# A change to a kernel

A Trainium2 kernel in raw Bass. Each change is traced through the code before it is run; then its result is given, and at the end why.

## The inputs

From the reference program:

~~~python
D_MODEL = 2048
BATCH = 1
SEQ = 512
DEPTH = 2
N_EVEN = (DEPTH + 1) // 2
N_ODD = DEPTH // 2
RMS_EPS = 1e-6
DA_HEADS = 8
DA_QK_DIM = 64
DA_V_DIM = 2 * DA_QK_DIM
DA_WIDTH = DA_HEADS * DA_V_DIM
DA_QK_WIDTH = DA_HEADS * 2 * DA_QK_DIM
DA_QBLOCK = 128
GD_HEADS = 8
GD_DK = 128
GD_DV = 128
GD_WIDTH = GD_HEADS * GD_DV
GD_QKV = 2 * GD_HEADS * GD_DK + GD_WIDTH
GD_CONV = 4
GD_CHUNK = 64
EVEN_MIX = DA_WIDTH + GD_WIDTH
EV_A_END = 2 * DA_QK_WIDTH + 2 * DA_WIDTH
EV_SPLITS = (DA_QK_WIDTH, 2 * DA_QK_WIDTH, 2 * DA_QK_WIDTH + DA_WIDTH, EV_A_END, EV_A_END + GD_QKV, EV_A_END + GD_QKV + GD_WIDTH, EV_A_END + GD_QKV + GD_WIDTH + GD_HEADS)
EVEN_IN = EV_A_END + GD_QKV + GD_WIDTH + 2 * GD_HEADS
SW_HEADS = 32
SW_KV_HEADS = 4
SW_GROUP = SW_HEADS // SW_KV_HEADS
SW_HEAD_DIM = 64
SW_WIDTH = SW_HEADS * SW_HEAD_DIM
SW_KV_WIDTH = SW_KV_HEADS * SW_HEAD_DIM
SW_WINDOW = 128
ODD_SPLITS = (SW_WIDTH, SW_WIDTH + SW_KV_WIDTH, SW_WIDTH + 2 * SW_KV_WIDTH)
def setup_inputs(seed: int = 0) -> dict:
    key = jax.random.key(seed)
    ks = jax.random.split(key, 21)
    f32 = jnp.float32
    d = D_MODEL
    def nrm(k, shape, s):
        return jax.random.normal(k, shape, f32) * s
    dt = jnp.exp(jax.random.uniform(ks[14], (N_EVEN, GD_HEADS), f32, math.log(1e-3), math.log(1e-1)))
    return {
        'x': nrm(ks[0], (BATCH, SEQ, d), 1.0),
        'c': nrm(ks[1], (BATCH, d), 1.0),
        'norm_w': 1.0 + nrm(ks[2], (DEPTH, d), 0.02),
        'ada_w': nrm(ks[3], (DEPTH, d, 3 * d), 0.5 * d ** -0.5),
        'ada_b': nrm(ks[4], (DEPTH, 3 * d), 0.02),
        'ev_w_in': nrm(ks[5], (N_EVEN, d, EVEN_IN), d ** -0.5),
        'ev_w_out': nrm(ks[6], (N_EVEN, EVEN_MIX, d), EVEN_MIX ** -0.5),
        'ev_lam_q1': nrm(ks[7], (N_EVEN, DA_QK_DIM), 0.1),
        'ev_lam_k1': nrm(ks[8], (N_EVEN, DA_QK_DIM), 0.1),
        'ev_lam_q2': nrm(ks[9], (N_EVEN, DA_QK_DIM), 0.1),
        'ev_lam_k2': nrm(ks[10], (N_EVEN, DA_QK_DIM), 0.1),
        'ev_diff_norm': 1.0 + nrm(ks[11], (N_EVEN, DA_V_DIM), 0.02),
        'ev_conv_w': nrm(ks[12], (N_EVEN, GD_CONV, GD_QKV), GD_CONV ** -0.5),
        'ev_A_log': jnp.log(jax.random.uniform(ks[13], (N_EVEN, GD_HEADS), f32, 1.0, 16.0)),
        'ev_dt_bias': dt + jnp.log(-jnp.expm1(-dt)),
        'ev_delta_norm': 1.0 + nrm(ks[15], (N_EVEN, GD_DV), 0.02),
        'od_w_in': nrm(ks[16], (N_ODD, d, ODD_IN), d ** -0.5),
        'od_w_out': nrm(ks[17], (N_ODD, SW_WIDTH, d), SW_WIDTH ** -0.5),
        'od_sinks': nrm(ks[18], (N_ODD, SW_HEADS), 0.5),
        'final_norm_w': 1.0 + nrm(ks[19], (d,), 0.02),
    }
def setup_inputs(seed=0):
    import zlib
    import numpy as np
    out = dict(_drawn_inputs(seed))
    spreads = {}
    factors = {'norm_w': 8.0,
     'ada_b': 3.316,
     'ev_lam_q1': 64.0,
     'ev_lam_k1': 64.0,
     'ev_lam_q2': 8.0,
     'ev_lam_k2': 8.0,
     'ev_diff_norm': 8.0,
     'ev_A_log': 3.03,
     'ev_delta_norm': 8.0,
     'od_sinks': 64.0,
     'final_norm_w': 8.382}
    for name, (base, spread) in spreads.items():
        noise = np.random.default_rng([zlib.crc32(name.encode()), seed]).standard_normal(out[name].shape)
        drawn = base * np.exp(spread * noise) if base else spread * noise
        out[name] = jnp.asarray(drawn.astype(out[name].dtype))
    for name, factor in factors.items():
        out[name] = (out[name] * factor).astype(out[name].dtype)
    return out
~~~

## The kernel

This version passes the check below. Parts that the changes do not touch are left out, as marked.

~~~python
from contextlib import ExitStack
import numpy as np
import concourse.bass as bass
from concourse import mybir
F32 = mybir.dt.float32
F32R = mybir.dt.float32r
ALU = mybir.AluOpType
ACT = mybir.ActivationFunctionType
AX = mybir.AxisListType.X
P = 128
D = 2048
T = 512
KC = D // P
# ... lines 14 to 18 left out
NH0 = 8
NC0 = 8
SEC0 = [5, 4, 6, 7, 0, 1, 2, 3]
N_EARLY = 6
# ... lines 23 to 28 left out
SPARE = {(0, 0): 1}
DIRECT = (2, 6, 10, 14)
ADDED = [k for k in range(KC) if k not in DIRECT]
STREAM0 = [(h, c) for h in range(NH0) for c in range(NC0) if not (c == 3 and h < N_EARLY)]
AT0 = {hc: n for n, hc in enumerate(STREAM0)}
NG1 = 4
GH = 8
SLOTS = 8
# ... lines 37 to 77 left out
def build(nc, t, debug=None):
    ctx = ExitStack()
    with ctx:
        def sb(name, shape, dt=F32, where=ctx):
            return where.enter_context(nc.sbuf_tensor(name, shape, dt))
        def sem(name):
            return ctx.enter_context(nc.semaphore(name))
        mov_hi = sb("mov_hi", [P, KC * T], F32R)
        mov_lo = sb("mov_lo", [P, KC * T], F32R)
        res = sb("res", [P, KC * T])
# ... lines 88 to 91 left out
        ones = sb("ones", [P, P])[:]
        ADA_W = 512
        ada_t = sb("ada_t", [P, 4 * ADA_W])
        ada_acc = sb("ada_acc", [P, ADA_W])
        params = sb("params", [P, PARAM_W])
        cols, conv_w, ada_b, dtb, alog, sink = [params[:, a:a + w] for a, w in PARAM_AT.values()]
        mod = sb("mod", [P, 96])
        modA = sb("modA", [P, 32])
        silu_c = sb("silu_c", [P, KC])
# ... lines 101 to 208 left out
        SA0, SA1, TR, OA, GO, GW = bank[2:8]
# ... lines 210 to 214 left out
        in_const = sem("in_const")
        in_x = [sem(f"in_x{q}") for q in range(4)]
        tanh_c = sem("tanh_c")
# ... lines 218 to 225 left out
        hn_ok = sem("hn_ok")
# ... lines 227 to 236 left out
        ada_col = sem("ada_col")
# ... lines 238 to 245 stand in the diff
        proj = sem("proj")
# ... lines 247 to 253 left out
        gates_ok = sem("gates_ok")
# ... lines 255 to 315 left out
        dy_ok = sem("dy_ok")
# ... lines 317 to 334 left out
        t1_ok = sem("t1_ok")
# ... lines 336 to 351 left out
        def wait(eng, s, v):
            if v > 0:
                eng.wait_ge(s, v)
# ... lines 355 to 360 left out
                self.eng.wait_ge(self.sem, self.n)
# ... lines 362 to 368 stand in the diff
        EW = 2 * NB_E * P
# ... lines 370 to 382 left out
        Q = [slice(32 * q, 32 * q + 32) for q in range(4)]
# ... lines 384 to 399 left out
        C_NORM, C_FIN, C_DIFF, C_DELTA = 16, 48, 64, 65
        LATE = [k for k in range(KC) if k % NH0 < NH0 - 1] + [KC - 1, NH0 - 1]
        DA_S, DA_B, DA_C, DA_T = (0, 0, 0, 13), (0, 5, 8, 13), (4, 7, 12, 15), (8, 8, 13, 18)
# ... lines 403 to 409 stand in the diff
        SCAN = ((None, 59, 61), (63, 65, 67), (68, 70, 72), (73, 75, 77))
# ... lines 411 to 414 left out
        L1_T = [[(16 * w + 17, 16 * w + 20) for w in range(4)] for g in range(NG1)]
        L1_V = [[16 * w + 25 for w in range(3)] + [73] for g in range(NG1)]
        L1_T[-1][3], L1_V[-1][3] = (66, 67), 69
        KV_SPLIT = {4: 3}
# ... lines 419 to 425 stand in the diff
            return {s: left.get(s, []) + own.get(s, []) for s in {*left, *own}}
# ... lines 427 to 432 left out
        IN_BASE = 16 * len(SPARE)
# ... lines 434 to 441 left out
        def _(sp):
            sp.dma_start(params[:], t["params"]).then_inc(in_par, 16)
            for q in range(4):
                sp.dma_start(res[:, q * 4 * T:(q + 1) * 4 * T], t["x_t"][q]).then_inc(in_x[q], 16)
            def load_w(it, m, n0):
                if it * m + n0 < 2:
                    sp.wait_ge(wle_ok, 7 + n0)
                wait(sp, w_lo_ok, it * (4 * m) + 4 * (n0 - 1))
                sp.dma_start(w_raw[w_ring(n0)][:], w_pack[bass.ds(it * m + n0, 1), :, :].rearrange("a p c -> (a p) c"))\
                    .then_inc(in_w[w_ring(n0)], 16)
            def first_ada(n, q):
                (e, h), before = PIECES[n], LAST_PIECE.get(PIECES[n][0] - 1, -1)
                if e > 0 and q in UNITS[before]:
                    sp.wait_ge(ada_p_used, P_USED[before] + UNITS[before].index(q) + 1)
# ... lines 456 to 459 left out
            def early_w(e):
                wait(sp, wle_ok, e - 1)
# ... lines 462 to 477 left out
            sp.dma_start(lamv[:], t["lam"]).then_inc(in_const, 16)
            sp.dma_start(sums[:], t["consts2"]).then_inc(in_const, 16)
            sp.dma_start(const[:], t["consts0"]).then_inc(in_const, 16)
            load_w(0, 0, 0)
            load_w(0, 0, 1)
# ... lines 483 to 495 stand in the diff
                        sp.wait_ge(g_spilled, 16)
# ... lines 497 to 501 left out
            def out_loads(i, n0, nxt, xr_, base):
                for c in range(2):
                    wait(sp, res_ok, i * 2 + (base + c - 1))
                    n = 2 * i + c
                    sp.dma_start(xr_[c][:, 0:T], x_spill[n] if base else t["x_t"][n // 4, :, n % 4 * T:n % 4 * T + T])\
# ... lines 507 to 523 stand in the diff
            for i in range(6):
# ... lines 525 to 538 left out
            def group_loads(g):
                for c in range(1, 9):
                    if c == 2:
                        wait(sp, s1_ok, g * GH)
                        for r in range(2):
# ... lines 544 to 550 stand in the diff
            sp.wait_ge(spilled, 16 * 16)
            load_w(0, 2, N_OUT1 + 1)
            load_w(0, 2, N_OUT1 + 2)
            sp.wait_ge(y1_ok, 4 * NG1)
# ... lines 555 to 569 left out
        def _(pe):
# ... lines 571 to 594 left out
            def ada_products(n, q):
                if q == UNITS[n][0]:
                    wait(pe, ada_col_out, n)
                pe.wait_ge(*in_piece(n, q))
                for j in range(4):
                    kk = 4 * q + j
# ... lines 601 to 609 left out
            def early(e, part):
                kk, k = part // 2, 2 * e + part // 2
# ... lines 612 to 625 left out
            for i, k in enumerate(DIRECT):
                pe.wait_ge(sq_ok, k + 1)
                mm(OA, ones, hh[i % 2][:], start=(i == 0), stop=False).then_inc(ss_d, 1)
# ... lines 629 to 632 left out
            mm(OA, ones, sqx[:], start=False, stop=True).then_inc(ss_k, 1)
# ... lines 634 to 734 left out
            def inverse_u(h, l):
                settle()
                pe.wait_ge(w_ok[l], h + 1)
                blocks(SA0, lambda q, i, c: Y[Q[q], c], lambda q, i, c: XX[Q[q], 1, c]).then_inc(u_ok[l], 1)
            def last_y(h):
                settle()
                pe.wait_ge(xlast_ok, h + 1)
                for i in range(TT):
                    for q in (0, 2):
                        c = slice(32 * i, 32 * i + 32)
                        ins = mm(SA0[Q[q + 1], c], MT[Q[q], i, 32:64], XX[Q[q], 0, c], start=True, stop=True,
                                 tile_position=(32 * q, 32 * q + 32))
                ins.then_inc(y_ok, 1)
            def last_z(h):
                settle()
                pe.wait_ge(yev_ok, h + 1)
                for i in range(TT):
                    c = slice(32 * i, 32 * i + 32)
                    for q in (0, 2):
                        mm(SA1[Q[q], P + 32 * i:P + 32 * i + 32], Y[Q[q + 1], c], XX[Q[q + 1], 1, c], start=True, stop=True,
                           tile_position=(32 * q + 32, 32 * q))
# ... lines 756 to 780 left out
            def solve(h, c):
                if c == 0:
                    settle()
                    wait(pe, gy_ok, h)
# ... lines 785 to 804 left out
            def scores(h, b):
                if b == 0:
                    pe.wait_ge(aqk_ok, h * 2 + 2)
                    pe.wait_ge(off_ok[3], h + 1)
                elif b == 2 and h < NH0 - 1:
                    pe.wait_ge(vtok_ok, h + 1)
                    if h == 0:
                        pe.wait_ge(gates_ok, 2)
                    wait(pe, dy_ok, h)
                elif b > 1 or h == NH0 - 1:
                    pe.wait_ge(da_t, h * 8 + 2 * b)
                    if h < NH0 - 1:
                        pe.wait_ge(ATev_ok, h * 4 + 2)
                E, a = P * (b + 1), DA_S_AT[b] if h < NH0 - 1 else 0
                for m, dst in enumerate(DA_BANKS[b] if h < NH0 - 1 else (SA0, SA1)):
                    mm(dst[:, a:a + E], aq[R[m], b * P:b * P + P], ak[R[m], 0:E], start=True, stop=True).then_inc(sc_ok, 1)
            def turn(h, b):
# ... lines 822 to 828 left out
                    ins = nc.tensor.transpose((SA0 if b < 2 and h < NH0 - 1 else TR)[:, j:j + P], plane(h, b)[0][0][:, j:j + P], ident)
# ... lines 830 to 855 stand in the diff
                        if slot is not None and slot // (8 * SLOTS) == first // (8 * SLOTS):
                            st.setdefault(slot - first, []).append(lambda c=c, product=product: product(h, c))
            def tail_stages(h):
                st = {}
                scan_stages(h, st, 8 * SLOTS)
                for b in range(TT):
                    last = h == NH0 - 1
# ... lines 863 to 870 stand in the diff
                st = {24: [g_rows] if h == 0 else [],
                      22: [lambda: k_tokens(h)], 26: [lambda: kk_products(h)],
# ... lines 873 to 880 stand in the diff
                        st.setdefault(slot, []).append(lambda l=l, product=product: product(h, l))
                st.setdefault(INV[3][0], []).append(lambda: last_y(h))
                st.setdefault(INV[3][1], []).append(lambda: last_z(h))
                return st
            def head(h, before=None):
# ... lines 886 to 890 left out
                    st.update({8: [gates_turn], 18: [gates_sums]})
# ... lines 892 to 898 stand in the diff
                    p = proj_part(h, s)
                    if p is not None:
                        n = AT0[h, 0] + p // SLOTS
# ... lines 902 to 914 left out
                              first=KC, order=LATE)
# ... lines 916 to 923 stand in the diff
                for c in range(2):
                    if first:
                        proj_slot(n0 + c, 2, i, SLOTS - 1, first=KC, order=LATE)
# ... lines 927 to 934 stand in the diff
            out_chunks(0, N_OUT0, 0, True, False, osq)
# ... lines 936 to 970 left out
            def scores1(g, w):
# ... lines 972 to 975 left out
                wait(pe, t1_ok, 16 * g + 4 * w)
                wait(pe, ev1_ok, g * GH + 2 * w)
                for n in range(4):
                    for half_ in range(2):
                        q0, k0 = n * P + 64 * half_, n % 2 * 256 + 64 * half_
                        for r in range(2):
                            ins = mm(SC1[n // 2][r][R[half_], k0:k0 + 192], q1[R[r], w * T + q0:w * T + q0 + 64],
                                     kcur[R[r], q0:q0 + 192], start=True, stop=True, tile_position=(64 * r, 64 * half_))
                    if n % 2 == 1:
                        ins.then_inc(s1_ok, 1)
# ... lines 986 to 993 stand in the diff
                    ins = nc.tensor.transpose((TR, OA)[u % 2][:, n * P:n * P + P], pr[u % 2][:, n * P:n * P + P], ident)
                ins.then_inc(tr1_ok, 1)
            def values1(g, w):
# ... lines 997 to 1007 left out
                for n in range(1, 4):
                    for half_, out in enumerate((GO, TR)):
                        q0 = n * P + 64 * half_
                        for r in range(2):
# ... lines 1012 to 1020 stand in the diff
                    st.setdefault(L1_T[g][w][0], []).append(lambda w=w: turn1(g, 2 * w))
# ... lines 1022 to 1028 stand in the diff
                for s in range(8 * SLOTS):
                    for f in st.get(s, []):
# ... lines 1031 to 1095 left out
        def _(act):
            f = nc.scalar.activation
            step = Chain(act, a_step)
            def split_hi(n0, m, it, q):
                r = w_ring(n0)
                if q == 0:
# ... lines 1102 to 1104 left out
                    wait(act, proj, it * m + (n0 - 1))
# ... lines 1106 to 1108 left out
            f(silu_c[:], cols[:, 0:KC], ACT.Tanh, scale=0.5).then_inc(tanh_c, 1)
            nc.scalar.preload_act_table_set("natural_log_exp_and_others")
            for k in range(KC):
                if k in DIRECT:
                    buf = hh[DIRECT.index(k) % 2]
                    wait(act, ss_d, DIRECT.index(k) - 1)
                else:
                    buf = added_buf(ADDED.index(k))
                    wait(act, sqx_ok, ADDED.index(k) - 3)
                if k % 4 == 0:
                    act.wait_ge(in_x[k // 4], 16)
                f(buf[:], res[:, k * T:k * T + T], ACT.Square).then_inc(sq_ok, 1)
# ... lines 1121 to 1123 left out
            def affine(k, A, B, buf):
                act.wait_ge(hn_ok, k + 1)
# ... lines 1126 to 1128 left out
            rstd(rstd0[:], OA, 1.0 / D).then_inc(rstd_ok, 1)
            def early_hi(e):
                act.wait_ge(in_w[e % 2], 16 * (e // 2 + 1))
                wait(act, proj_e, e - 1)
# ... lines 1133 to 1145 left out
            f(ba_f[:], PJ[0], ACT.Copy).then_inc(ba_sb, 1)
            act.wait_ge(lo_ok, KC)
# ... lines 1148 to 1153 stand in the diff
                step(f(g_tmp[1][:], g_tmp[1][:], ACT.Exp))
                f(g_tmp[1][:], g_tmp[1][:], ACT.Ln, bias=1.0).then_inc(gsteps_a, 1)
            def gates_b():
# ... lines 1157 to 1159 left out
                f(egl[:].rearrange("p t h -> p (t h)"), OA[:, 96:128], ACT.Exp).then_inc(gsteps_a, 1)
# ... lines 1161 to 1166 left out
            def conv_tanh(h, i):
# ... lines 1168 to 1170 left out
                f((tmpK, tmpQ, tmpK)[i][:], (kbuf[h % 2], cq, cv)[i][:], ACT.Tanh, scale=0.5).then_inc(tanh_ok, 1)
            def q_square(h):
                act.wait_ge(silu_ok, silu_n(h, "q"))
                wait(act, osum_ok, h)
# ... lines 1175 to 1182 left out
            def z_tanh(h, c):
# ... lines 1184 to 1186 left out
                f(tmpK[:], PJ[w_ring(n0)], ACT.Tanh, scale=0.5).then_inc(tanh_ok, 1)
            def aqk_out(h, i):
                n0 = AT0[h, 4 + i]
                act.wait_ge(proj, n0 + 1)
                f((aq, ak)[i][:], PJ[w_ring(n0)], ACT.Copy, scale=(0.125, 1.0)[i]).then_inc(aqk_ok, 1)
# ... lines 1192 to 1208 left out
            def y_copy(h):
                act.wait_ge(y_ok, h * 3 + 3)
                f(Y[Q[1], :], SA0[Q[1], 0:P], ACT.Copy)
                f(Y[Q[3], :], SA0[Q[3], 0:P], ACT.Copy).then_inc(yev_ok, 1)
# ... lines 1213 to 1215 left out
            def new_values(h, c):
                act.wait_ge(U_ok, h * 4 + c + 1)
                f(vnew[:], GW[:, 2 * P:3 * P], ACT.Copy, scale=khalf[:, c:c + 1]).then_inc(vn_ok, 1)
# ... lines 1219 to 1225 left out
            def exps(h, b):
                E = plane_cols(h, b)
                pb, s_ = plane(h, b)
                for m in range(2):
                    act.wait_ge(da_m, h * 8 + (2 * b + m + 1))
                    f(pb[m][:, E], pb[m][:, E], ACT.Exp, scale=-1.0, bias=s_[:, m:m + 1],
                      accum_out=s_[:, 2 + m:3 + m]).then_inc(da_p, 1)
# ... lines 1233 to 1242 left out
            def att_square(h):
                act.wait_ge(pv_ok, h + 1)
                f(pa[1][:], OA, ACT.Square).then_inc(dsq_ok, 1)
# ... lines 1246 to 1256 left out
            def tail_stages(h):
                st = {}
                for b in range(TT):
                    last = h == NH0 - 1
# ... lines 1261 to 1372 left out
            def z1_tanh(g, w):
# ... lines 1374 to 1377 left out
                f(u1[:], PJ[w_ring(n0)], ACT.Tanh, scale=0.5).then_inc(th1_ok, 1)
            def q1_copy(g, w):
                n0 = N_L1 + 2 * w
                act.wait_ge(proj, g * 8 + (n0 + 1))
                f(q1[:, w * T:w * T + T], PJ[w_ring(n0)], ACT.Copy, scale=0.125).then_inc(q1_ok, 1)
            def exps1(g, u):
                act.wait_ge(m1_ok, g * GH + u + 1)
                for n in range(4):
                    f(pr[u % 2][:, n * P:n * P + P], pr[u % 2][:, n * P:n * P + P], ACT.Exp,
                      scale=-1.0, bias=st1[u % 2][:, n:n + 1], accum_out=st1[u % 2][:, 4 + n:5 + n])
# ... lines 1388 to 1412 left out
            def split_y1(ks):
                for k in ks:
                    act.wait_ge(y1_ok, k + 1)
                    f(mov_hi[:, k * T:k * T + T], res[:, k * T:k * T + T], ACT.Copy).then_inc(hi_ok, 1)
# ... lines 1417 to 1423 left out
            def final_scale(i, c):
                n = 2 * i + c
                if n < N_POOL:
                    act.wait_ge(osq_ok, KC + n + 1)
                    f(res[:, n * T:n * T + T], res[:, n * T:n * T + T], ACT.Copy,
                      scale=cols[:, C_FIN + n:C_FIN + n + 1]).then_inc(fsc_ok, 1)
# ... lines 1430 to 1435 left out
            for p, (t0, t1) in enumerate(PARTS):
                for c in range(2):
# ... lines 1438 to 1441 left out
                    f(osq2[c][:, t0:t1], res[:, k * T + t0:k * T + t1], ACT.Square).then_inc(sq_part, 1)
                act.wait_ge(oss_ok, p + 2)
                step(f(rs2[0][:, t0:t1], (TR, OA)[p][:, t0:t1], ACT.Ln, scale=1.0 / D, bias=EPS))
                f(GO[:, t0:t1], rs2[0][:, t0:t1], ACT.Exp, scale=-0.5).then_inc(frs_ok[0], 1)
                f(rs2[1][:, t0:t1], rs2[0][:, t0:t1], ACT.Exp, scale=-0.5).then_inc(frs_ok[1], 1)
        @block.vector
        def _(dve):
# ... lines 1449 to 1456 left out
            V.memset(ones, 1.0)
            V.memset(ada_row[:], 0.0).then_inc(zero_ok, 1)
            dve.wait_ge(in_par, 16)
            dve.wait_ge(tanh_c, 1)
# ... lines 1461 to 1484 stand in the diff
                V.tensor_tensor((hh + sq)[k % 4][:], res[:, k * T:k * T + T], rstd0[:], ALU.mult).then_inc(hn_ok, 1)
# ... lines 1486 to 1489 left out
            def norm1(k):
                if k >= 4:
                    dve.wait_ge(lo_ok, 2 * KC + k - 3)
                V.scalar_tensor_tensor(out=(h1 + osq)[k % 4][:], in0=res[:, k * T:k * T + T], scalar=modA[:, KC + k:KC + k + 1],
                                       in1=rstd1[:], op0=ALU.mult, op1=ALU.mult).then_inc(hn_ok, 1)
            def split_lo1(k):
                dve.wait_ge(hi_ok, 2 * KC + k + 1)
                V.scalar_tensor_tensor(out=mov_lo[:, k * T:k * T + T], in0=(h1 + osq)[k % 4][:], scalar=mod[:, 48 + k:48 + k + 1],
                                       in1=mov_hi[:, k * T:k * T + T].bitcast(F32), op0=ALU.add, op1=ALU.subtract).then_inc(lo_ok, 1)
            ada_acc_of = lambda e: (ada_acc, ada_row)[e % 2][:]
            def early_ada(n, q):
                e, acc = PIECES[n][0], ada_acc_of(PIECES[n][0])[:, piece_cols(n)]
                if q == 0:
                    dve.wait_ge(silu_c_ok, 1)
                    wait(dve, ada_col, LAST_PIECE.get(e - 2, -1) + 1)
# ... lines 1505 to 1517 left out
            for m, k in enumerate(ADDED):
                if m > 0:
                    dve.wait_ge(sq_ok, k + 1)
                    wait(dve, sqx_ok, m - 1)
                    V.tensor_tensor(sqx[:], sqx[:], added_buf(m)[:], ALU.add).then_inc(sqx_ok, 1)
            def lam_sums():
                dve.wait_ge(in_const, 48)
                lv = lamv[:].rearrange("p (a b c) -> p a b c", a=2, b=2)
                step(V.tensor_tensor(lamp[:].rearrange("p (a c) -> p a c", a=2), lv[:, :, 0, :], lv[:, :, 1, :], ALU.mult))
                V.tensor_reduce(small[:, 8:10], lamp[:].rearrange("p (a c) -> p a c", a=2), AX, ALU.add).then_inc(gsteps, 1)
# ... lines 1528 to 1549 left out
            for n, (e, h) in enumerate(PIECES):
# ... lines 1551 to 1557 left out
                if UNITS[n][0] == 0:
                    wait(dve, ada_col, LAST_PIECE.get(e - 2, -1) + 1)
                    V.tensor_copy(acc, GW[:, piece_cols(n)]).then_inc(ada_row_ok, 1)
                else:
                    dve.wait_ge(ade_used, D_USED[n + 1])
                    V.tensor_tensor(acc, GW[:, piece_cols(n)], acc, ALU.add).then_inc(ada_row_ok, 1)
# ... lines 1564 to 1567 left out
                V.scalar_tensor_tensor(out=modA[:, k2], in0=mod[:, KC + ks[0]:KC + ks[-1] + 1], scalar=1.0,
                                       in1=cols[:, C_NORM + ks[0]:C_NORM + ks[-1] + 1],
                                       op0=ALU.add, op1=ALU.mult).then_inc(modA_ok, 1)
# ... lines 1571 to 1725 left out
            def inverse_level(h, l):
# ... lines 1727 to 1744 left out
                else:
# ... lines 1746 to 1748 left out
                    V.tensor_scalar(tile4(X64[:])[Q[1], :, 0:32], tile4(SA1[Q[1], 0:P]), -1.0, None, ALU.mult).then_inc(xfin_ok, 1)
# ... lines 1750 to 1752 left out
            def right_side(h, c):
                dve.wait_ge(ws_ok, h * 3 + c)
                r = rhs[:, c * P:c * P + P]
                V.scalar_tensor_tensor(out=r, in0=GW[:, 0:P], scalar=c_kg[:, c, h:h + 1], in1=r,
                                       op0=ALU.mult, op1=ALU.add).then_inc(rhs_ok, 1)
            def new_state(h, c):
# ... lines 1759 to 1762 left out
                V.scalar_tensor_tensor(out=S[:], in0=S[:], scalar=egl[:, c, h:h + 1],
                                       in1=GW[:, P:2 * P], op0=ALU.mult, op1=ALU.add).then_inc(S_ok, 1)
# ... lines 1765 to 1782 left out
            def combine(h, b):
# ... lines 1784 to 1789 left out
                V.scalar_tensor_tensor(out=pb[0][:, E], in0=pb[1][:, E], scalar=s_[:, 7:8], in1=pb[0][:, E],
                                       op0=ALU.mult, op1=ALU.add).then_inc(da_a, 1)
# ... lines 1792 to 1797 left out
            def tail_stages(h):
                st = {}
                scan_stages(h, st, 8 * SLOTS)
# ... lines 1801 to 1808 stand in the diff
                st.setdefault(LAST_VALUES if last else 19, []).insert(0, lambda: sums_in(h))
                st.setdefault(LAST_VALUES + 1 if last else 21, []).append(lambda: sums_lo(h))
                st.setdefault(29, []).append(lambda: gated(h, OA, pa[1], WSUB, 0, drn_ok, dy_ok))
# ... lines 1812 to 1831 left out
            def head(h, before=None):
# ... lines 1833 to 1836 left out
                else:
                    for slot, stage in ((9, gates_a), (12, gates_b), (19, gates_c), (21, gates_d)):
                        st[slot] = [stage] + st.get(slot, [])
# ... lines 1840 to 1847 stand in the diff
                        split_y(1)
                    p = proj_part(h, s)
                    if p is not None and p % 2 == 1:
                        split_lo(AT0[h, 0] + p // SLOTS + 1, 0, 0, p % SLOTS // 2)
# ... lines 1852 to 1858 stand in the diff
                    split_y(5)
            head(0)
# ... lines 1861 to 1874 stand in the diff
                if s in LAST_W:
                    split_lo(N_OUT0 + 1, 0, 0, LAST_W.index(s))
            split_y(KC - 2)
            split_y(KC - 1)
            def add_square(n, base, osq_):
                seen = (KC - 2) * (base // KC)
                dve.wait_ge(osq_ok, base + n + 1)
# ... lines 1882 to 1884 left out
                V.tensor_tensor(acc[:], acc[:], osq_[n % 2][:], ALU.add).then_inc(acc_ok, 1)
            def out_chunks(i, n0, base, xr_, xbase, gate, osq_, last_n=False, after=None, split=False):
                for c in range(2):
                    for q in range(4):
                        if not (last_n and c == 1) and not (split and c == 0):
                            split_lo(n0 + c + 1, 2, i, q)
# ... lines 1891 to 1901 stand in the diff
                                           scalar=mod[:, bass.ds(i * 2 + (gate + c), 1)], in1=xr_[c][:, 0:T],
                                           op0=ALU.mult, op1=ALU.add).then_inc(res_ok, 1)
                    if after is not None:
                        after(i, c)
            out_chunks(0, N_OUT0, 0, xr, 0, 32, osq, split=True)
# ... lines 1907 to 1923 stand in the diff
                if k >= 1:
# ... lines 1925 to 1938 left out
            def z1_silu(g, c):
                dve.wait_ge(th1_ok, g * 4 + c + 1)
                V.scalar_tensor_tensor(out=res[:, bass.ds(g * (4 * T) + c * T, T)], in0=u1[:], scalar=1.0,
                                       in1=PJ[w_ring(N_L1 + 2 * c + 1)], op0=ALU.add, op1=ALU.mult).then_inc(z1_ok, 1)
            blk = lambda ap: ap.rearrange("p (n c) -> p n c", n=4)
            def biased1(g, w, hf):
                dve.wait_ge(s1_ok, 8 * g + 2 * w + hf + 1)
                for r in range(2):
                    if g + w + hf > 0:
                        dve.wait_ge(mn1_ok, 16 * g + 4 * w + 2 * hf - 1 + r)
                    V.scalar_tensor_tensor(out=both[r][:], in0=dist1[:, hf * 512:hf * 512 + 512],
                                           scalar=con("slope1")[:, g * GH + 2 * w + r:g * GH + 2 * w + r + 1],
                                           in1=SC1[hf][r], op0=ALU.mult, op1=ALU.subtract).then_inc(t1_ok, 1)
                if hf == 0:
                    wait(dve, tr1_ok, GH * g + 2 * w)
                for r in range(2):
                    dve.wait_ge(t1_ok, 16 * g + 4 * w + 2 * hf + r + 1)
# ... lines 1956 to 1992 left out
            def group_stages(g):
                st = {14: [lambda: v_group(g)]}
                for w in range(4):
# ... lines 1996 to 1998 left out
                    st.setdefault(16 * w + 9, []).append(lambda w=w: biased1(g, w, 0))
                    st.setdefault(16 * w + 10, []).append(lambda w=w: biased1(g, w, 1))
                    st.setdefault(16 * w + 11, []).append(lambda w=w: maxima1(g, w, 0))
# ... lines 2002 to 2008 stand in the diff
                for s in range(8 * SLOTS):
# ... lines 2010 to 2016 left out
                    if g == NG1 - 1 and s == 8 * SLOTS - 1:
# ... lines 2018 to 2025 stand in the diff
                    dve.wait_ge(hi_ok, 3 * KC + k + 1)
                    V.tensor_tensor(mov_lo[:, k * T:k * T + T], res[:, k * T:k * T + T],
# ... lines 2028 to 2033 left out
            normalize1(NG1 - 1, 7)
            split_y1(range(6, 8))
# ... lines 2036 to 2042 stand in the diff
            split_y1(range(12, 14))
            split_lo(N_OUT1 + 1, 0, 0, 3)
# ... lines 2045 to 2051 stand in the diff
            for q in range(4):
                split_lo(N_OUT1 + KC - 1, 0, 0, q)
            add_square(KC - 3, KC, osq2)
            for p, (t0, t1) in enumerate(PARTS):
                for c in range(2):
                    k = KC - 2 + c
                    dve.wait_ge(part_ok, 2 * p + c + 1)
                    dve.wait_ge(in_xr[c], 16 * 16 + IN_BASE)
                    V.scalar_tensor_tensor(out=res[:, k * T + t0:k * T + t1], in0=PJ[w_ring(N_OUT1 + k)][:, t0:t1],
                                           scalar=mod[:, 80 + k:80 + k + 1], in1=xr2[c][:, t0:t1],
                                           op0=ALU.mult, op1=ALU.add).then_inc(res_part, 1)
# ... lines 2063 to 2081 left out
    return np.ascontiguousarray(np.concatenate(parts, axis=1)), np.ascontiguousarray(np.concatenate(lam, axis=1))
def turned_tokens(x):
    return np.ascontiguousarray(np.asarray(x, np.float32)[0].T.reshape(4, 4, P, T).transpose(0, 2, 1, 3)).reshape(4, P, 4 * T)
def packed_weights(w_in0, w_out0, w_in1, w_out1):
# ... lines 2086 to 2091 left out
    for n, (w, at) in enumerate(cols):
        out[n] = w[:, at:at + P].reshape(KC, P, P).transpose(1, 0, 2)
    first = np.empty((8, P, 2, NB_E, P), np.float32)
    for b, at in enumerate([8208 - P] + [SEC0[3] * 1024 + h * P for h in range(N_EARLY)]):
        first[:, :, :, b, :] = w_in0[:, at:at + P].reshape(8, 2, P, P).transpose(0, 2, 1, 3)
# ... lines 2097 to 2103 stand in the diff
    return first.reshape(32, P, 2048), np.ascontiguousarray(late).reshape(16 * 8, P, 1024)
def turned_back(out):
    halves = [out[:, KC * a:KC * b].reshape(P, KC, b - a).transpose(2, 1, 0).reshape(b - a, D) for a, b in ((0, 256), (256, 512))]
    return np.ascontiguousarray(np.concatenate(halves, axis=0))[None]
def kernel(**inputs):
    import concourse.bacc as _bacc
    from concourse.bass_utils import run_bass_kernel_spmd as _run
    nc = _bacc.Bacc("TRN2", target_bir_lowering=False, num_devices=1)
    arrays = {"x_t": turned_tokens(inputs["x"])}
# ... lines 2113 to 2118 stand in the diff
    build(nc, t)
    r = _run(nc, [{f"in_{name}": a for name, a in arrays.items()}], core_ids=[0])
    return turned_back(r.results[0]["out_0"])
~~~

## The check

Each version is built for the chip and then run in the instruction-level simulator with its race detector on. The run must end, and the outputs must be finite and agree with the reference within bounds. A version can fail by a data race, a semaphore race, a deadlock, NaN or inf, wrong values, a read of memory that it has not written, or a refusal by the build. The simulator fills memory that was never written with NaN and refuses most reads of bytes that still belong to an earlier tile.

## Change 1, to the kernel above

~~~diff
--- before.py
+++ after.py
@@ -238,8 +238,6 @@
         ada_col_out = sem("ada_col_out")
         in_ada = [sem(f"in_ada{i}") for i in range(2)]
         ada_used = sem("ada_used")
-        ada_sum = sem("ada_sum")
-        ada_out = sem("ada_out")
         in_w = [sem(f"in_w{i}") for i in range(2)]
         w_hi_ok = sem("w_hi_ok")
         w_lo_ok = sem("w_lo_ok")
@@ -362,7 +360,9 @@
         QEPS = P * EPS ** 0.5
         N_POOL = 5
         ADA_AT = [32 + 4 * b for b in (0, 1, 2, 3, 8, 9, 10, 11, 4, 5, 6, 7, 12, 13, 14, 15)]
-        B_OUT0, B_L1 = NH0, NH0 + 4
+        N_LATE, LATE_FROM, LATE_SLOTS = 128, 6, 5 * 8 * SLOTS - 14
+        late_slot = [LATE_FROM + p * LATE_SLOTS // N_LATE for p in range(N_LATE)]
+        c_row, c_tanh = res[:, 4 * T:8 * T], res[:, 0:4 * T]
         OUT_D, OUT_P = [(5, 7), (7, 9), (9, 11), (11, 13), (13, 16)], [(0, 1), (1, 2), (2, 3), (3, 4), (4, 5)]
         N_OUT0 = len(STREAM0)
         N_KV, N_L1, N_OUT1 = N_OUT0 + KC, N_OUT0 + KC + 4, N_OUT0 + KC + 36
@@ -403,7 +403,6 @@
         LAST_S, LAST_C, LAST_T = (-2, 0, 3, 4), (0, 2, 4, 6), (2, 4, 7, 8)
         LAST_HI, LAST_LO = {1: 3, 4: 4, 6: 5, 8: 6}, {1: 3, 4: 4, 7: 5, 9: 6}
         LAST_W = (0, 3, 5, 7)
-        LAST_ADA = 10
         DA_S_AT = (0, P, 0, 0)
         DA_BANKS = ((SA0, SA1), (SA0, SA1), (OA[:, P:4 * P], TR), (SA0, SA1))
         SLOT_VALUES, LAST_VALUES, LAST_SUMS = 19, 9, 11
@@ -419,7 +418,6 @@
         SC1 = ((SA0, SA1), (GW, OA))
         TAIL1 = [((0, 0), (0, 1))] + [((1, n), (0, n + 2)) for n in range(5)] + [((1, 5),)]
         SPLIT1 = [range(4, 6), range(6, 8), range(8, 10), range(10, 12), range(12, 14), range(14, 15), range(15, 16)]
-        L1_ADA = (2, 4, 5, 6)
         def merged(own, before):
             left = {s - 8 * SLOTS: fs for s, fs in before.items() if s >= 8 * SLOTS}
             own = {s: fs for s, fs in own.items() if s < 8 * SLOTS}
@@ -483,13 +481,19 @@
             sp.wait_ge(ada_p_used, P_USED[-1])
             sp.wait_ge(ade_used, D_USED[-1])
             def ada_pair(n):
-                wait(sp, ada_used, 2 * n - 2)
+                wait(sp, ada_used, n - 1)
                 sp.dma_start(ada_t[:, n % 2 * 2 * ADA_W:(n % 2 + 1) * 2 * ADA_W], ada_late[n]).then_inc(in_ada[n % 2], 16)
+            sp.wait_ge(hn_ok, KC)
+            sp.dma_start(c_row, t["c_row"]).then_inc(in_const, 16)
+            for n in range(2):
+                ada_pair(n)
             def head_loads(h):
                 for c in range(NC0):
                     if (h, c) in AT0 and not (c == 0 and h == 0):
                         load_w(0, 0, AT0[h, c] + 1)
-                    ada_pair(8 * h + c)
+                    for n in range(2, N_LATE):
+                        if late_slot[n - 2] // SLOTS == h * NC0 + c:
+                            ada_pair(n)
                     if c == 3 and h == 0:
                         sp.wait_ge(grow_ok, 1)
                         sp.dma_start(g_spill[:, :], kd[0:NH0, :]).then_inc(g_spilled, 16)
@@ -507,17 +511,12 @@
                         .then_inc(in_xr[c], 16)
                     if n > 0 and (nxt or n < KC - 2):
                         load_w(i, 2, n0 + c + 2)
-                    if not base and n > 0:
-                        ada_pair(8 * B_OUT0 + 2 * n)
-                        ada_pair(8 * B_OUT0 + 2 * n + 1)
             def out_stores(i):
                 for c in range(2):
                     sp.wait_ge(res_ok, i * 2 + (c + 1))
                     sp.dma_start(x_spill[bass.ds(i * 2 + c, 1), :, :].rearrange("a p t -> (a p) t"),
                                  res[:, bass.ds(i * (2 * T) + c * T, T)]).then_inc(spilled, 16)
             load_w(0, 2, N_OUT0 + 1)
-            for n in range(2):
-                ada_pair(8 * B_OUT0 + n)
             load_w(0, 2, N_OUT0 + 2)
             sp.wait_ge(dy_ok, NH0)
             out_loads(0, N_OUT0, True, xr, 0)
@@ -544,7 +543,6 @@
                             sp.dma_start(kcur[R[r], P:P + T],
                                          k_spill[bass.ds(g * 64, 64), :]).then_inc(in_kv, 16)
                     load_w(g, 8, N_L1 + c)
-                    ada_pair(8 * (B_L1 + g) + c - 1)
             group_loads(0)
             for g in range(1, NG1):
                 group_loads(g)
@@ -830,26 +828,12 @@
                 ins.then_inc(at_ok, 1)
             def values(h):
                 pe.wait_ge(ATev_ok, h * 4 + 4)
-                pe.wait_ge(ada_out, h + 1)
+                wait(pe, dy_ok, h)
                 for b in range(TT):
                     for j in range(b + 1):
                         a = (b * (b + 1) // 2 + j) * P
                         ins = mm(OA[:, b * P:b * P + P], vtok[:, j, :], AT[:, a:a + P], start=(j == 0), stop=(j == b))
                 ins.then_inc(pv_ok, 1)
-            def ada_stage(b, out):
-                pe.wait_ge(ada_used, 16 * (b + 1))
-                wait(pe, ada_out, b)
-                for j in range(4):
-                    for q in range(4):
-                        ins = mm(out[Q[q], j:j + 1], ada_acc[:, j * P + 32 * q:j * P + 32 * q + 32], ones[:, 0:1], start=True, stop=True,
-                                 tile_position=(0, 32 * q))
-                ins.then_inc(ada_sum, 1)
-            def head_ada(h):
-                if h == 0:
-                    pe.wait_ge(gates_ok, 2)
-                else:
-                    pe.wait_ge(dy_ok, h)
-                ada_stage(h, OA)
             def scan_stages(h, st, first):
                 for c, slots in enumerate(LAST_SCAN if h == NH0 - 1 else SCAN):
                     for slot, product in zip(slots, (scan_a, solve, scan_b)):
@@ -863,8 +847,6 @@
                     if not last or b > 0:
                         st.setdefault((LAST_S if last else DA_S)[b], []).append(lambda b=b: scores(h, b))
                     st.setdefault((LAST_T if last else DA_T)[b], []).append(lambda b=b: turn(h, b))
-                if not last:
-                    st[0].append(lambda: head_ada(h))
                 st.setdefault(LAST_VALUES if last else SLOT_VALUES, []).append(lambda: values(h))
                 return st
             def head_stages(h):
@@ -873,8 +855,6 @@
                       48: [lambda: v_tokens(h)],
                       I0 + 22: [lambda: across_y(h)], I0 + 24: [lambda: across_z(h)],
                       60: [lambda: av_tokens(h)]}
-                if h == NH0 - 1:
-                    st[62] = [lambda: head_ada(h)]
                 scan_stages(h, st, 0)
                 for l in (1, 2):
                     for slot, product in zip(INV[l], (inverse_y, inverse_z, inverse_u)):
@@ -892,7 +872,7 @@
                 if before is not None:
                     st[23] = [lambda: norm_sums(before)]
                 if h == NH0 - 1:
-                    st[8 * SLOTS + LAST_S[0]].append(lambda: scores(h, 0))
+                    st.setdefault(8 * SLOTS + LAST_S[0], []).append(lambda: scores(h, 0))
                 for s in range(NC0 * SLOTS):
                     for f in st.get(s, []):
                         f()
@@ -916,8 +896,6 @@
             def row_sums(stage, osq_):
                 pe.wait_ge(acc_ok, (KC - 2) * (stage + 1))
                 mm(TR, ones, (sqa0, sqa1)[stage][:], start=True, stop=False)
-                if stage == 0:
-                    ada_stage(B_OUT0 + 3, OA)
                 pe.wait_ge(osq_ok, KC * (stage + 1))
                 mm(TR, ones, osq_[1][:], start=False, stop=True).then_inc(oss_ok, 1)
             def out_chunks(i, n0, base, first, last, osq_):
@@ -927,8 +905,6 @@
                     else:
                         for s in range(SLOTS):
                             proj_slot(n0 + c, 2, i, s, (res_ok, i * 2 + (base + c - 1)))
-                            if s == 1 and c == 0 and i % 2 == 0:
-                                ada_stage(B_OUT0 + i // 2 - 1, OA)
                 if last:
                     row_sums(0, osq_)
             pe.wait_ge(dy_ok, NH0)
@@ -986,8 +962,6 @@
             def turn1(g, u):
                 pe.wait_ge(r1_ok, g * GH + u + 1)
                 wait(pe, ev1_ok, g * GH + u - 1)
-                if u == 7:
-                    pe.wait_ge(ada_out, B_L1 + g + 1)
                 if u % 2 == 0:
                     wait(pe, y1_ok, g * 4 + u // 2)
                 for n in range(4):
@@ -1012,9 +986,6 @@
                             ins = mm(out[R[r], n * 64:n * 64 + 64], vcur[R[half_], n - 1, :], prT[r][R[half_], T + q0:T + q0 + 64],
                                      start=False, stop=(n == 3), tile_position=(64 * half_, 64 * r))
                 ins.then_inc(pv1_ok, 1)
-            def ada1(g):
-                pe.wait_ge(t1_ok, 16 * g + 16)
-                ada_stage(B_L1 + g, OA)
             def group_stages(g):
                 st = {}
                 for w in range(4):
@@ -1022,7 +993,6 @@
                     st.setdefault(L1_T[g][w][1], []).append(lambda w=w: turn1(g, 2 * w + 1))
                     st.setdefault(L1_V[g][w], []).append(lambda w=w: values1(g, w))
                     st.setdefault(16 * w + 9, []).append(lambda w=w: scores1(g, w))
-                st[L1_T[g][3][0]].append(lambda: ada1(g))
                 return st
             def group(g, before=None):
                 st = merged(group_stages(g), group_stages(before) if before is not None else {66: [v_second]})
@@ -1148,6 +1118,8 @@
             for h, (buf, bank_) in enumerate(zip(hh + sq + [sqx, rstd0], (PJ[1], SA0, SA1, TR, GO, OA))):
                 act.wait_ge(proj_e, 9 + h)
                 f(buf[:], bank_, ACT.Tanh, scale=0.5).then_inc(tanh_ok, 1)
+            act.wait_ge(in_const, 64)
+            f(c_tanh, c_row, ACT.Tanh, scale=0.5).then_inc(tanh_c, 1)
             def gates_a():
                 act.wait_ge(gsteps, 2)
                 f(g_tmp[0][:], ba_t[:, :, 0:8], ACT.Tanh, scale=0.5)
@@ -1461,24 +1433,13 @@
             step(V.scalar_tensor_tensor(out=silu_c[:], in0=silu_c[:], scalar=1.0, in1=cols[:, 0:KC],
                                         op0=ALU.add, op1=ALU.mult))
             V.tensor_scalar(silu_c[:], silu_c[:], 0.5, None, ALU.mult).then_inc(silu_c_ok, 1)
-            def ada_tile(kk):
-                w, c = ada_t[:, kk % 4 * ADA_W:(kk % 4 + 1) * ADA_W], silu_c[:, kk:kk + 1]
-                if kk == 0:
-                    ins = V.tensor_scalar(ada_acc[:], w, c, None, ALU.mult)
-                else:
-                    ins = V.scalar_tensor_tensor(out=ada_acc[:], in0=w, scalar=c, in1=ada_acc[:], op0=ALU.mult, op1=ALU.add)
-                ins.then_inc(ada_used, 1)
-            def ada_next(b, kk):
-                dve.wait_ge(in_ada[kk // 2 % 2], IN_BASE + 64 * b + 16 * (kk // 4 + 1))
-                if kk > 0:
-                    dve.wait_ge(ada_used, 16 * b + kk)
-                else:
-                    wait(dve, ada_sum, b)
-                ada_tile(kk)
-            def ada_finish(b, out):
-                dve.wait_ge(ada_sum, b + 1)
-                c = slice(ADA_AT[b], ADA_AT[b] + 4)
-                V.tensor_tensor(mod[:, c], out[:, 0:4], ada_b[:, c], ALU.add).then_inc(ada_out, 1)
+            def ada_piece(p):
+                w, at = ada_t[:, p % 2 * 1024:p % 2 * 1024 + 1024], ADA_AT[p // 8] + p // 2 % 4
+                dve.wait_ge(in_ada[p % 2], IN_BASE + 16 * (p // 2 + 1))
+                wait(dve, ada_used, p)
+                V.tensor_tensor_reduce(out=w, in0=w, in1=c_row[:, p % 2 * 1024:p % 2 * 1024 + 1024], scale=0.5,
+                                       scalar=(mod if p % 2 else ada_b)[:, at:at + 1], op0=ALU.mult, op1=ALU.add,
+                                       accum_out=mod[:, at:at + 1]).then_inc(ada_used, 1)
             def norm0(k):
                 if k >= 4:
                     dve.wait_ge(lo_ok, k - 3)
@@ -1801,8 +1762,6 @@
                 last = h == NH0 - 1
                 for b in range(1 if last else 0, TT):
                     st.setdefault((LAST_S if last else DA_B)[b], []).append(lambda b=b: biased(h, b))
-                if not last:
-                    st[0].append(lambda: ada_finish(h, OA))
                 for b in range(TT):
                     st.setdefault((LAST_C if last else DA_C)[b], []).append(lambda b=b: combine(h, b))
                 st.setdefault(25, []).append(lambda: gated(h, GO, tA, WDN, NH0, grn_ok, gy_ok))
@@ -1840,8 +1799,12 @@
                 for s in range(NC0 * SLOTS):
                     for g in st.get(s, []):
                         g()
-                    if s % 4 == 0:
-                        ada_next(h, s // 4)
+                    if h == 0 and s == 4:
+                        dve.wait_ge(tanh_c, 2)
+                        step(V.scalar_tensor_tensor(out=c_row, in0=c_tanh, scalar=1.0, in1=c_row, op0=ALU.add, op1=ALU.mult))
+                    for p in range(N_LATE):
+                        if late_slot[p] == h * NC0 * SLOTS + s:
+                            ada_piece(p)
                     if h == NH0 - 1 and s == 8 * SLOTS - 2:
                         biased(h, 0)
                         split_y(0)
@@ -1852,7 +1815,6 @@
                 if h == NH0 - 1:
                     split_y(2)
                     split_y(3)
-                    ada_finish(h, OA)
                 z_silu(h, 7)
                 if h == NH0 - 1:
                     split_y(4)
@@ -1861,14 +1823,9 @@
             for h in range(1, NH0):
                 head(h, h - 1)
             tail = tail_stages(NH0 - 1)
-            def ada_four(n):
-                for kk in range(n % 4 * 4, n % 4 * 4 + 4):
-                    ada_next(B_OUT0 + n // 4, kk)
             for s in range(max(tail) + 1):
                 for g in tail.get(s, []):
                     g()
-                if s == LAST_ADA:
-                    ada_four(0)
                 if s in LAST_LO:
                     split_y(2 * LAST_LO[s])
                     split_y(2 * LAST_LO[s] + 1)
@@ -1891,11 +1848,6 @@
                     if 2 * i + c >= 2:
                         add_square(2 * i + c - 1, base, osq_)
                     n = 2 * i + c
-                    if base == 0:
-                        if n % 4 == 0 and n > 0:
-                            ada_finish(B_OUT0 + n // 4 - 1, OA)
-                        if n > 0:
-                            ada_four(n)
                     dve.wait_ge(proj, i * 2 + (n0 + c + 1))
                     dve.wait_ge(in_xr[c], i * 16 + (xbase + 16) + IN_BASE)
                     V.scalar_tensor_tensor(out=res[:, bass.ds(i * (2 * T) + c * T, T)], in0=PJ[w_ring(n0 + c)],
@@ -1907,17 +1859,16 @@
             for i in range(6):
                 out_chunks(i + 1, N_OUT0, 0, xr, 0, 32, osq)
             out_chunks(7, N_OUT0, 0, xr, 0, 32, osq)
+            dve.wait_ge(ada_used, N_LATE)
             V.scalar_tensor_tensor(out=modA[:, KC:2 * KC], in0=mod[:, 64:80], scalar=1.0,
                                    in1=cols[:, C_NORM + KC:C_NORM + 2 * KC], op0=ALU.add, op1=ALU.mult)\
                 .then_inc(modA_ok, 1)
             V.memset(kcur[:, 0:P], 0.0)
             split_lo(N_KV + 1, 0, 0, 0)
-            ada_finish(B_OUT0 + 3, OA)
             for q in (1, 2):
                 split_lo(N_KV + 1, 0, 0, q)
             dve.wait_ge(rstd_ok, 2)
             dve.wait_ge(modA_ok, len(PIECES) + 1)
-            dve.wait_ge(ada_out, B_OUT0 + 4)
             for k in range(KC + 1):
                 if k < KC:
                     norm1(k)
@@ -2002,7 +1953,6 @@
                     st.setdefault(16 * w + 12, []).append(lambda w=w: maxima1(g, w, 1))
                     st.setdefault(16 * w + 15, []).append(lambda w=w: normalize1(g, 2 * w))
                     st.setdefault(16 * w + 16, []).append(lambda w=w: normalize1(g, 2 * w + 1))
-                st[L1_T[g][3][0]].append(lambda: ada_finish(B_L1 + g, OA))
                 return st
             def group(g, before=None):
                 st = merged(group_stages(g), group_stages(before) if before is not None else {66: [v_second]})
@@ -2018,8 +1968,6 @@
                         split_y1(range(2, 4))
                     elif s % 2 == 1:
                         split_lo(N_L1 + s // SLOTS + 1, 8, g, s % SLOTS // 2)
-                    if s % 16 in L1_ADA:
-                        ada_next(B_L1 + g, s // 16 * 4 + L1_ADA.index(s % 16))
                 z1_silu(g, 3)
             def split_y1(ks):
                 for k in ks:
@@ -2036,7 +1984,6 @@
             split_lo(N_OUT1 + 1, 0, 0, 1)
             split_y1(range(8, 10))
             turn1_parts(NG1 - 1, 6)
-            ada_finish(B_L1 + NG1 - 1, OA)
             split_lo(N_OUT1 + 1, 0, 0, 2)
             split_y1(range(10, 12))
             turn1_parts(NG1 - 1, 7)
@@ -2045,7 +1992,6 @@
             split_y1(range(14, 15))
             gated1(NG1 - 1, 3)
             split_y1(range(15, 16))
-            dve.wait_ge(ada_out, 16)
             out_chunks(0, N_OUT1, KC, xr2, 8 * 16, 80, osq2, split=True)
             for i in range(6):
                 out_chunks(i + 1, N_OUT1, KC, xr2, 8 * 16, 80, osq2)
@@ -2097,7 +2043,7 @@
     return out.reshape(len(cols), P, KC * P), first.reshape(8, P, 2 * NB_E * P)
 def packed_ada(w):
     first = w[0, :, 0:2 * D].reshape(4, 4, P, 2, 8, 256).transpose(4, 0, 2, 1, 3, 5)
-    late = np.concatenate([w[0, :, 2 * D:3 * D], w[1, :, D:2 * D], w[1, :, 0:D], w[1, :, 2 * D:3 * D]], axis=1).reshape(KC // 2, 2, P, 16, 512).transpose(3, 0, 2, 1, 4)
+    late = np.concatenate([w[0, :, 2 * D:3 * D], w[1, :, D:2 * D], w[1, :, 0:D], w[1, :, 2 * D:3 * D]], axis=1).T.reshape(64, P, 2, 1024).transpose(0, 2, 1, 3)
     first = np.ascontiguousarray(first).reshape(8, 4, P, 2048)
     for e in {e for e, h in PIECES if h is not None}:
         first[e] = first[e].reshape(4, P, 4, 2, 2, P).transpose(0, 1, 4, 2, 3, 5).reshape(4, P, 2048)
@@ -2113,6 +2059,7 @@
     arrays["params"], arrays["lam"] = packed_params(inputs)
     arrays["w_pack"], arrays["w_early"] = packed_weights(*(np.asarray(inputs[n])[0] for n in ("ev_w_in", "ev_w_out", "od_w_in", "od_w_out")))
     arrays["ada_first"], arrays["ada_late"] = packed_ada(np.asarray(inputs["ada_w"]))
+    arrays["c_row"] = np.ascontiguousarray(np.broadcast_to(np.asarray(inputs["c"], np.float32).reshape(1, -1), (P, D)))
     arrays["consts0"], arrays["consts1"], arrays["consts2"] = constants()
     t = {name: nc.dram_tensor(f"in_{name}", list(a.shape), F32, kind="ExternalInput").ap() for name, a in arrays.items()}
     t["out"] = nc.dram_tensor("out_0", [P, KC * T], F32, kind="ExternalOutput").ap()
~~~

### Trace

Step 1. Hunks in order.
- Semaphores `ada_sum`, `ada_out` go.
- `N_LATE`=128, `LATE_FROM`=6, `LATE_SLOTS`=306, `late_slot`, and views `c_row` (res chunks 4-7) and `c_tanh` (chunks 0-3) come. `B_OUT0`, `B_L1`, `LAST_ADA`, `L1_ADA` go.
- SP: `ada_pair` waits `n - 1`; a `c_row` DMA adds to `in_const`; pairs follow `late_slot`. Pairs in the layer 0 output and in layer 1 go.
- PE: `ada_stage`, `head_ada`, `ada1` go (OA, ada_acc). `values` waits on `dy_ok`; the last head's slot 62 uses `setdefault`.
- ACT: a Tanh from c_row into c_tanh increments `tanh_c`.
- DVE: `ada_piece` uses `tensor_tensor_reduce`; silu is built at head 0 slot 4; `ada_finish` calls go; a wait on `ada_used` 128 comes.
- Host: `late` is transposed; `c_row` is added to the arrays.

Step 2. Is the layout right? The concatenation is [2048, 8192]. Its transpose reshapes to (64, P, 2, 1024), then `transpose(0, 2, 1, 3)` gives (64, 2, P, 1024), returned as 128 blocks of [P, 1024]. Piece p is output block p//2, half p%2. The column is `ADA_AT[p // 8] + p // 2 % 4`: p=0,1 give 32; p=8 gives 36; p=32 gives 64; p=127 gives 95. The concatenation order (gate 0, scale 1, shift 1, gate 1) matches `ADA_AT`. Half p%2 of c_row multiplies, and c_row is D=2048=4T wide. Correct.

Step 3. Value: c_row becomes (tanh(c/2)+1)·c, and `scale=0.5` restores silu. Even pieces seed with ada_b, odd ones with mod, which the even piece wrote. `wait(dve, ada_used, p)` orders that read. The Trainium skill's VectorE page says a same-engine read after write needs a semaphore; it is present. The operands are fp32 in SBUF, two tensors and a [P,1] scalar, all from partition 0, so no quadrant mismatch arises. The Trainium skill does not describe this instruction's builder rules; its operand forms break no stated rule.

Step 4. Ring of ada_t. Slot n%2 is 1024 wide (4·512 in all). Pair n overwrites piece n-2; `wait(sp, ada_used, n - 1)` means pieces 0..n-2 are complete. n=2 waits 1, n=127 waits 126. The consumer waits `IN_BASE + 16 * (p // 2 + 1)`: p=0 waits 32, p=2 waits 48 on in_ada[0]. IN_BASE=16 was the base of the old waits on both semaphores too. Two DMAs of one slot never overlap, because n waits for the piece n-2 that consumed the former. The ring closes.

Step 5. Lifetime of c_row. It is loaded after `sp.wait_ge(hn_ok, KC)`, so norm0's reads of res are finished; the Square reads preceded rstd0. ACT waits `in_const` 64 and then writes chunks 0-3. DVE waits `tanh_c` 2 at slot 4; the first piece is slot 6, and `step` orders the in-place product. The last piece is at slot 6 + 127·306//128 = 309, head 4 slot 53. What in layer 0 writes res chunks 0-7? `gated(h, OA, pa[1], WSUB, 0, ...)` suggests chunk h, and `z_silu(h, 7)` runs at the end of head h. Head 0 may overwrite chunk 0 after slot 63, when c_tanh is spent; chunk 4 would first be hit after slot 319, past 309. The bodies of these two functions are left out, but the constant `5*8*SLOTS - 14` fits that plan. Early gates would go to chunks 8-13 by the `NH0` argument; that line is unseen too.

Step 6. Does `in_const` mix increments? `lam_sums` waits 48, and the new DMA is a fourth increment. The DMA skill page warns that two DMAs in flight on one semaphore can fill each other's count. The c_row DMA is issued only after `hn_ok` 16, and hn_ok k+1 needs `lo_ok` k-3, hence modulation columns and the early adaLN. Whether some engine has already passed a wait of 48 by then is on left-out lines, as is the place where `lam_sums` is called. This stays open; if no wait of 48 precedes, it is a semaphore race.

Step 7. Does SP pacing deadlock? Group c=0 of head 0 holds only p=0 (slot 6), so pair 2 is issued. Group 1 (slots 8-15): p=1 at 8, p=2 at 10, p=3 at 13, p=4 at 15, issuing pairs 3-6. Piece p is issued behind piece p-2, so DVE finds its data without needing a later piece. Next, `load_w(0, 0, AT0[h, c] + 1)` in group c now comes after SP waited for group c-1's last piece. DVE in group c splits that weight, so with aligned slots the load is issued in time.

Heads 0-5 have only seven chunks, and `proj_part` is left out. In head 0 group 3 has p=8,9,10 at 25, 27, 29, so the c=4 load, index 4, waits for slot 29. If `proj_part` ran chunk index 3 so early that its split of index 4 came before slot 29, DVE would wait on a weight behind its own piece. An idle gap at c=3 puts the split at slot 33 and is safe. SP already had to wait for `grow_ok`, fed by `gates_c` at slot 19, before reaching that load, so the passing schedule tolerated a load behind that wait for head 0. For heads 1-5 the lines do not say.

Step 8. PE waits that left with ada. OA in `values(h)`: one former reader is gated(h-1), closed by `wait(pe, dy_ok, h)`. `scores` b=2 at slot 0 keeps its `gates_ok` 2 and `dy_ok` waits. For head 7, does `turn` into TR at tail slot 2 miss the `dy_ok` 7 that slot 62 supplied? It follows combine(7) on DVE, which is after gated(6), so `dy_ok` 7 is not missed; TR's last reader, `vtok_copy(7)`, is closed by the wait of `turn` on `vtok_ok`. Layer 1: `turn1` writes OA after `r1_ok` of u, which needs all four n blocks and hence both halves of `biased1`; earlier w already relied on that.

Step 9. Readers of mod. Output gates 32-47 come from p<32, and piece 127 waited `ada_used` 127, so they are ordered. modA for layer 1 comes after `ada_used` 128, which also covers mod 48-63 and 80-95; ACT goes through `hn_ok`/`modA_ok`.

Step 10. Keys and names. `st.setdefault(8 * SLOTS + LAST_S[0], [])` replaces the append that needed the removed slot 62. DVE's and PE's `st[0].append` are removed together. `tanh_c` at 2 leaves the wait of 1 valid, since the second increment comes long after it. SBUF does not grow.

Step 11. Forecast. Layout, ring and accumulation close. The riskiest new access is c_row inside res, closed by `sp.wait_ge(hn_ok, KC)` at the front and the last slot 309 at the back. Left open are the shared `in_const` count and SP pacing against `proj_part`, neither shown to fail by the printed lines. A pass is the likelier forecast.

Verdict before the run: it passes the check (chance of passing: 66 in 100).

### Result

The version failed with a semaphore race.

~~~text
SemaphoreRace: DVE (I-13950) waits for semaphore $101 in_const >= 48, which can be met by SP (I-135) (incremented it to 16), SP (I-136) (incremented it to 32), SP (I-137) (incremented it to 48) and also by SP (I-136) (incremented it to 32), SP (I-137) (incremented it to 48), SP (I-145) (incremented it to 64): on hardware the wait may pass after either.
~~~

## Trying a fix

Step 6 found this fault: `lam_sums` makes DVE wait for `in_const` 48, and SP's I-145, the `c_row` load, adds the count to 64 without being ordered after that wait. The load needs a semaphore of its own, which ACT's wait for 64 must follow.

~~~diff
--- before.py
+++ after.py
@@ -214,4 +214,5 @@
         in_par = sem("in_par")
         in_const = sem("in_const")
+        in_c_row = sem("in_c_row")
         in_x = [sem(f"in_x{q}") for q in range(4)]
         tanh_c = sem("tanh_c")
@@ -485,5 +486,5 @@
                 sp.dma_start(ada_t[:, n % 2 * 2 * ADA_W:(n % 2 + 1) * 2 * ADA_W], ada_late[n]).then_inc(in_ada[n % 2], 16)
             sp.wait_ge(hn_ok, KC)
-            sp.dma_start(c_row, t["c_row"]).then_inc(in_const, 16)
+            sp.dma_start(c_row, t["c_row"]).then_inc(in_c_row, 16)
             for n in range(2):
                 ada_pair(n)
@@ -1119,5 +1120,5 @@
                 act.wait_ge(proj_e, 9 + h)
                 f(buf[:], bank_, ACT.Tanh, scale=0.5).then_inc(tanh_ok, 1)
-            act.wait_ge(in_const, 64)
+            act.wait_ge(in_c_row, 16)
             f(c_tanh, c_row, ACT.Tanh, scale=0.5).then_inc(tanh_c, 1)
             def gates_a():
~~~

With `in_c_row`, the wait for `in_const` 48 can be met only by the three constant loads, and ACT waits for exactly one load. The change removed two semaphores, so one more fits. The main risk is a fault hidden behind this one: SP pacing of `ada_pair` against `load_w`, or a layer 0 write into res chunks 4 to 7 before slot 309. Neither is shown by the printed lines, so a pass is likelier. Chance of passing: 70 in 100.

The patched version deadlocked.

~~~text
DeadlockException: Deadlock detected!
simulate(): machine quiescent with 41 timeline(s) still parked — deadlock:
  Core 0: DVE waits for ACT, ACT waits for SP, SP waits for DVE.
  Core 0: DVE is stuck at I-14117 (TensorTensor, kernel.py:1428): w_hi_ok (Sem137) is 16 and must be >= 
~~~

### A second try, on top of the first

The semaphore race is gone; a deadlock it hid, of the kind step 7 left open, now shows. `w_hi_ok` 16 is four weights of four quarters, so DVE likely needs index 4. ACT likely lacks that load. SP issues it in group c=4, since head 0 has no c=3 chunk, behind group 3's pairs 10 to 12, which wait for `ada_used` 9 to 11. Pieces 8 to 10 run at slots 25, 27 and 29, so DVE likely splits index 4 before reaching the last of them. The change put those waits ahead of the load. Loads must follow the dense index of `AT0`: stream chunk k of a head at slot 8k, behind only pairs of earlier slots. This also mends heads 1 to 5, and keeps the `grow_ok` wait ahead of group 3's pairs.

~~~diff
--- before.py
+++ after.py
@@ -491,9 +491,10 @@
             def head_loads(h):
                 for c in range(NC0):
-                    if (h, c) in AT0 and not (c == 0 and h == 0):
-                        load_w(0, 0, AT0[h, c] + 1)
                     for n in range(2, N_LATE):
-                        if late_slot[n - 2] // SLOTS == h * NC0 + c:
+                        if late_slot[n - 2] // SLOTS == h * NC0 + c - 1:
                             ada_pair(n)
+                    k = AT0[h, 0] + c
+                    if 0 < k < AT0.get((h + 1, 0), N_OUT0):
+                        load_w(0, 0, k + 1)
                     if c == 3 and h == 0:
                         sp.wait_ge(grow_ok, 1)
~~~

Seven chunks of eight parts leave at most eight idle slots in a head. Chunk k's load therefore has its `w_lo_ok` count by slot 8k - 1 and DVE first splits it no earlier than slot 8k + 1, wherever the idle slots lie. Pairs of slots below 8k precede it. The load order and last index stay. The remaining risk is an unseen write into res chunks 4 to 7, or a wrong value, that the deadlock hid. Chance of passing: 71 in 100.

The patched version passed the check.

The run confirms that both faults are gone; it does not test heads 1 to 5 alone, and the patch was not run on a chip. Together the two patches cure both and keep the pieces; group 3's pairs now wait behind `grow_ok`. "keeps the `grow_ok` wait ahead" is false: the failing version issued those pairs before `sp.wait_ge(grow_ok, 1)`. The slot bounds guess at `proj_part`, which is left out.

## Why change 1 failed

The first rule: an increment that a wait does not count is safe if it is ordered after the wait, or after the increments that the wait counted. The `c_row` load had neither order. Before the change the three constant loads were, by the printed lines and the message, the whole count, so 48 meant that all had landed. The Trainium skill's DMA page supports the rule: DMAs in flight on one semaphore can fill each other's count. A chip could therefore read a stale `lamv`, though the constants are issued far earlier; how often that would happen is not known (not run).

The second rule: SP issues in order, so a load that DVE needs early must not stand behind a wait that only a later DVE instruction meets. Before the change the first four pairs needed at most four products, since `ada_pair` waited for `2 * n - 2`, and DVE made one every four slots; load 4 was held by them only up to slot 12. The printed part of the deadlock message does not name SP's wait; that it was a pair's wait on `ada_used` is inferred from the code, and the patch that passed, which also moved load 4 ahead of the `grow_ok` wait, fits that.

The trace in hindsight. Step 6 found the place and cited the right warning, then left it open, and step 11 forecast a pass. The printed lines gave no ground for that: `hn_ok` is incremented by `norm0`, and the printed links from it lead to `lo_ok`, not to any wait on `in_const`; only left-out lines, such as the calls of `norm0` and `lam_sums`, could order one. ACT's added wait of 64 orders ACT, not DVE's 48. The step should have ranked the race first.

Step 7 asked the right question about SP pacing, but excused head 0 by the passing schedule's tolerance for `grow_ok`. By the step's own account of `grow_ok`, whose increment is left out, that tolerance covers a load after `gates_c` at slot 19, not one held until the piece at slot 29. The deadlock speaks against the safe case that it offered, an idle gap at c=3 with the split at slot 33. For heads 1 to 5 the step rightly said that the lines do not tell; no run tested them apart from head 0.

To carry over. When an increment is added to a semaphore on which some wait does not count it, check that it is ordered after that wait or after the increments that the wait counted; otherwise the new increment can stand in for an old one. When waits are added to an in-order issue queue, check that no load behind them has a consumer that must finish before the work that meets those waits can run.
